# A change to a kernel

A Trainium2 kernel in raw Bass. Each change is traced through the code before it is run; then its result is given, and at the end why.

## The inputs

From the reference program:

~~~python
D_MODEL = 1024
BATCH = 1
SEQ = 512
DEPTH = 2
BLOCK_Q = 128
EPS = 1e-6
SB_HEADS = 8
SB_HEAD_DIM = 64
MLA_HEADS = 8
MLA_Q_LORA = 256
MLA_KV_LORA = 128
MLA_NOPE = 64
MLA_ROPE = 32
MLA_V = 64
ROPE_THETA = 10000.0
DSA_HEADS = 8
DSA_HEAD_DIM = 64
IDX_HEADS = 8
IDX_DIM = 32
TOPK_MAX = 256
REL_BUCKETS = 32
REL_MAX_DIST = 128
N_BRANCH = 3
BRANCH_WIDTH = 512
IN_SIZES = (SB_HEADS * SB_HEAD_DIM, SB_HEADS * SB_HEAD_DIM, SB_HEADS * SB_HEAD_DIM,
            MLA_Q_LORA, MLA_KV_LORA, MLA_ROPE,
            DSA_HEADS * DSA_HEAD_DIM, DSA_HEAD_DIM, DSA_HEAD_DIM,
            IDX_HEADS * IDX_DIM, IDX_DIM, IDX_HEADS,
            BRANCH_WIDTH, BRANCH_WIDTH, BRANCH_WIDTH,
            N_BRANCH * D_MODEL)
D_IN = sum(IN_SIZES)
kernel_name = 'hybrid_sb_mla_dsa_gated_block'
_gather_rows = jax.vmap(lambda a, i: a[i])
_drawn_inputs = setup_inputs
def setup_inputs(seed: int = 0) -> dict:
    key = jax.random.key(seed)
    ks = jax.random.split(key, 17)
    f32 = jnp.float32
    def nrm(k, shape, scale):
        return jax.random.normal(k, shape, f32) * scale
    def gain(k, shape):
        return 1.0 + 0.02 * jax.random.normal(k, shape, f32)
    x = jax.random.normal(ks[0], (BATCH, SEQ, D_MODEL), f32)
    offset = jax.random.randint(ks[1], (BATCH, 1), 0, 1024, dtype=jnp.int32)
    positions = offset + jnp.arange(SEQ, dtype=jnp.int32)[None, :]
    return {
        'x': x,
        'positions': positions,
        'norm_g': gain(ks[2], (DEPTH, D_MODEL)),
        'w_in': nrm(ks[3], (DEPTH, D_MODEL, D_IN), D_MODEL ** -0.5),
        'mla_q_norm_g': gain(ks[4], (DEPTH, MLA_Q_LORA)),
        'mla_kv_norm_g': gain(ks[5], (DEPTH, MLA_KV_LORA)),
        'mla_w_uq': nrm(ks[6], (DEPTH, MLA_Q_LORA, MLA_HEADS * (MLA_NOPE + MLA_ROPE)), MLA_Q_LORA ** -0.5),
        'mla_w_ukv': nrm(ks[7], (DEPTH, MLA_KV_LORA, MLA_HEADS * (MLA_NOPE + MLA_V)), MLA_KV_LORA ** -0.5),
        'mla_q_g': gain(ks[8], (DEPTH, MLA_NOPE + MLA_ROPE)),
        'mla_k_g': gain(ks[9], (DEPTH, MLA_NOPE + MLA_ROPE)),
        'dsa_q_g': gain(ks[10], (DEPTH, DSA_HEAD_DIM)),
        'dsa_k_g': gain(ks[11], (DEPTH, DSA_HEAD_DIM)),
        'rel_bias': nrm(ks[12], (REL_BUCKETS, DSA_HEADS), 0.5),
        'gate_b': nrm(ks[13], (DEPTH, N_BRANCH, D_MODEL), 0.02),
        'w_branch': nrm(ks[14], (DEPTH, N_BRANCH, BRANCH_WIDTH, D_MODEL), BRANCH_WIDTH ** -0.5),
        'w_out': nrm(ks[15], (DEPTH, D_MODEL, D_MODEL), D_MODEL ** -0.5),
    }
def setup_inputs(seed=0):
    import zlib
    import numpy as np
    out = dict(_drawn_inputs(seed))
    spreads = {}
    factors = {'norm_g': 3.956,
     'mla_q_norm_g': 8.0,
     'mla_kv_norm_g': 8.0,
     'mla_q_g': 8.0,
     'mla_k_g': 8.0,
     'dsa_q_g': 8.0,
     'dsa_k_g': 8.0,
     'gate_b': 8.0}
    for name, (base, spread) in spreads.items():
        noise = np.random.default_rng([zlib.crc32(name.encode()), seed]).standard_normal(out[name].shape)
        drawn = base * np.exp(spread * noise) if base else spread * noise
        out[name] = __import__('jax').numpy.asarray(drawn.astype(out[name].dtype))
    for name, factor in factors.items():
        out[name] = (out[name] * factor).astype(out[name].dtype)
    return out
~~~

## The kernel

This version passes the check below. Parts that the changes do not touch are left out, as marked.

~~~python
from contextlib import ExitStack
import math
import numpy as np
import concourse.bass as bass
from concourse import mybir
ALU = mybir.AluOpType
ACT = mybir.ActivationFunctionType
F32 = mybir.dt.float32
F32R = mybir.dt.float32r
BF16 = mybir.dt.bfloat16
I32 = mybir.dt.int32
AX_X = mybir.AxisListType.X
P = 128
D = 1024
S = 512
DEPTH = 2
KT = D // P
ST = S // P
HEADS = 8
# ... lines 20 to 29 left out
SIZES = dict(sa_q=512, sa_k=512, sa_v=512, c_q=Q_LORA, c_kv=KV_LORA, k_pe=ROPE, ds_q=512, ds_k=HD,
             ds_v=HD, ix_q=HEADS * IDX_DIM, ix_k=IDX_DIM, ix_w=HEADS, z=3 * BW, g=3 * D)
# ... lines 32 to 52 left out
def constants():
# ... lines 54 to 57 left out
    ones = np.ones((P, P))
    per_head = (r[:, None] // HD == r[None, :] // HD) * 1.0
    first_qk = (r[:, None] < QK) * np.ones((P, P))
    big_eye = eye * -MASKED
    causal = np.where(r[None, :] > r[:, None], -1.0, 0.0)
    mats = np.concatenate([eye, suffix, all_later, ones, per_head, first_qk], 1)
# ... lines 64 to 90 left out
INDEX_UNITS = [(h, t) for h in range(HEADS) for t in range(1, ST)]
N_STICK = HEADS * ST
N_SOFT = 2 * HEADS * ST
# ... lines 94 to 105 left out
STEPS = N_STICK // 2
# ... lines 107 to 124 left out
        self.sem, self.name, self.known, self.layer = sem, name, known, layer
        self.n, self.events = 0, {}
    def tick(self, *event, by=1):
        self.n += by
        self.events[self.layer.l, event] = self.n
        return self.sem, by
# ... lines 131 to 134 left out
    def at(self, *event):
        return self.of(self.layer.l, *event)
# ... lines 137 to 140 left out
def build(nc, x, positions, norm_g, w_in, q_norm_g, kv_norm_g, w_uq, w_ukv, mla_q_g, mla_k_g,
          dsa_q_g, dsa_k_g, rel_bias, gate_b, w_branch, w_out, consts, out, bias_dram, known):
    signals = {}
    layer = Layer()
    ctx = ExitStack()
    with ctx:
# ... lines 147 to 154 left out
        def place(name, shape, dt, at=None):
# ... lines 156 to 165 left out
        eye, suffix_f, all_later_f, ones, per_head, first_qk = (
# ... lines 167 to 173 left out
        cos_sin = sb("cos_sin", [P, S])
# ... lines 175 to 190 left out
        ds_k = sb("ds_k", [P, S])
        ds_v = sb("ds_v", [P, ST, HD])
        ix_w = sb("ix_w", [P, ST, HEADS])
        score = sb("score", [P, STRIPS])
        chosen_at = cursor[0]
        chosen = sb("chosen", [P, STRIPS], BF16)
        sa_q_at = cursor[0]
        sa_q = sb("sa_q", [P, 4, S])
        sa_k = sb("sa_k", [P, 4, S])
        sa_v_at = cursor[0]
        sa_v = sb("sa_v", [P, ST, BW])
        tile_bytes = S * 4
        q_head = place("q_head", [P, 2, S], F32, sa_q_at)[0]
        q_rs = place("q_rs", [P, S], F32, sa_q_at + 2 * tile_bytes)[0]
        kp_sq = place("kp_sq", [P, S], F32, sa_q_at + 3 * tile_bytes)[0]
        k_head = place("k_head", [P, K_RING, S], F32, sa_q_at + 4 * tile_bytes)[0]
        v_b = place("v_b", [P, ST, BW], F32, sa_v_at)[0]
        y_dsa = place("y_dsa", [P, 4, S], F32, sa_v_at)[0]
        lora_at = cursor[0]
        cq_hi = sb("cq_hi", [P, 2, S], F32R)
        cq_lo = sb("cq_lo", [P, 2, S], F32R)
        ckv_hi = sb("ckv_hi", [P, S], F32R)
        ckv_lo = sb("ckv_lo", [P, S], F32R)
        bias = place("bias", [P, 2, STRIPS], F32, lora_at)[0]
        norm_at = cursor[0]
        norm_sq = sb("norm_sq", [P, S])
# ... lines 217 to 223 stand in the diff
        sp_hi, at = place("sp_hi", [P, 2, STRIPS], F32R, at)
        gain_row = place("gain_row", [P, D], F32, at)[0]
        stick_a, end = place("stick_a", [P, 2, S], F32, at)
        probs, at = place("probs", [P, PR, S], F32, tmp_at)
        probs_even, at = place("probs_even", [P, STRIPS], F32, at)
        probs_odd, at = place("probs_odd", [P, ODD, S], F32, at)
        probs_dsa = place("probs_dsa", [P, DSA_RING, S], F32, sa_q_at)[0]
        ix_q_hi, at = place("ix_q_hi", [P, 2, S], F32R, tmp_at)
        ix_q_lo, at = place("ix_q_lo", [P, 2, S], F32R, at)
        ix_k, at = place("ix_k_parts", [P, S], F32R, at)
        ix_relu, at = place("ix_relu", [P, 3, S], F32, at)
        ix_k_low, at = place("ix_k_low", [2 * IDX_DIM, S], F32R, at)
        assert at <= end, at - end
        ix_q = place("ix_q_parts", [P, HEADS, S], F32R, y_at)[0]
        soft4 = place("soft4", [P, S], F32, chosen_at)[0]
        soft = [soft3[:, 0, :], soft3[:, 1, :], soft3[:, 2, :], soft4[:, :]]
        sp_lo = place("sp_lo", [P, 4 * S], F32R, y_at + 4 * S * 4)[0]
        def lo_strip(o, kt, w):
            if o == 0:
                return sp_lo[:, SOFF[kt]:SOFF[kt] + w]
            return sp_lo[:, STRIPS + SOFF[kt] - S:STRIPS + SOFF[kt] - S + w] if kt else sp_tail[:, 0:w]
        cursor[0] = end
        assert cursor[0] <= base + arena_bytes, cursor[0] - base
        br_hi, at = place("br_hi", [P, 4, S], F32R, u_at)
        br_lo, at = place("br_lo", [P, 4, S], F32R, at)
        merged, at = place("merged", [P, KT, S], F32, at)
        assert at <= sa_v_at, (at, sa_v_at)
        gate, at = place("gate", [P, 4, S], F32, sa_v_at + 4 * S * 4)
        z_sig, at = place("z_sig", [P, 2, S], F32, at)
        m_lo, at = place("m_lo", [P, KT, S], F32R, at)
# ... lines 254 to 258 left out
        pos_f, at = place("pos_f", [P, S], F32, norm_at)
        edge, at = place("edge", [P, P], F32, at)
        step_f, at = place("step_w", [P, 32], F32, at)
        prev_f, at = place("prev_w", [P, 32], F32, at)
        step_b, at = place("step_parts", [P, 3, 32], BF16, at)
# ... lines 264 to 273 left out
        bank = [ctx.enter_context(nc.psum_tensor(f"bank{i}", [P, S], F32)) for i in range(8)]
# ... lines 275 to 280 left out
        setup_dve = signal("setup_dve")
# ... lines 282 to 298 left out
        dense = signal("dense")
        act_evac = signal("act_evac")
        dve_evac = signal("dve_evac")
# ... lines 302 to 316 left out
        sp_split = signal("sp_split")
# ... lines 318 to 341 left out
        dense_tiles = (["k_pe", "ix_q0"]
                       + ["sa_q0", "sa_q1", "sa_k0", "sa_k1"] + FILL
                       + ["qh0", "qh1"] + [t for p in range(1, HEADS // 2) for t in (f"kp{p}", f"qh{2 * p}", f"qh{2 * p + 1}")])
# ... lines 345 to 351 left out
        def dbank(tile):
            if tile in ("ix_q1", "kp0"):
                return bank[2]
            if tile.startswith("kp"):
                return bank[TILE["qh0"] % 2]
            if tile.startswith("qh") and tile != "qh0":
                return bank[TILE["qh1"] % 2]
            if tile == "z0_0":
                return bank[6]
            i = TILE[tile] - FIRST_GATE
            return bank[TILE[tile] % 2] if i < 0 else bank[GATE_RING[i % 4]]
        def bank_before(tile):
# ... lines 364 to 366 left out
            if tile.startswith("qh") and tile not in ("qh0", "qh1"):
                return (f"qh{int(tile[2]) - 1}",)
            if i in (FIRST_GATE, FIRST_GATE + 1):
                return f"kp{HEADS // 2 - 1}", f"qh{HEADS - 1}"
# ... lines 371 to 416 left out
        def reach_of(e, g, ready):
# ... lines 418 to 422 left out
            e.tensor_scalar(reach_tile(g)[:, 0:w], pos_f[:, 0:w], edge[:, g:g + 1], 1.0, ALU.is_le, ALU.mult
# ... lines 424 to 436 left out
        def _(sp_eng):
            e = sp_eng
            layer.l = 0
            def pieces(name, l):
# ... lines 441 to 453 left out
                if name == "uq":
                    v = slot[:, 0:2 * 8 * P].rearrange("p (c h n) -> p c h n", c=2, h=HEADS)
                    src = w_uq[l].rearrange("(c p) (h n) -> p c h n", p=P, h=HEADS)
# ... lines 457 to 460 left out
                if name == "ukv":
                    src = w_ukv[l].rearrange("p (h n) -> p h n", h=HEADS)
                    v = slot[:, 0:HEADS * P].rearrange("p (c h n) -> p c h n", c=2, h=HEADS)
# ... lines 464 to 505 left out
            e.wait_ge(*setup_dve.at("steps_zero"))
# ... lines 507 to 517 left out
            def load_gains():
                with nc.allow_non_contiguous_dma(reason="one gain per partition, once"):
# ... lines 520 to 541 left out
            for layer.l in range(DEPTH):
# ... lines 543 to 546 left out
                e.wait_ge(*dense.at(f"qh{HEADS - 1}"))
# ... lines 548 to 562 left out
        def slab_size(name):
            if name == "small":
                return KT * SMALL
            if name == "ukv":
                return HEADS * P
            return KT * 2 * P
        def last_use(name):
# ... lines 570 to 577 left out
            if name == "uq":
                return dense, (f"qh{HEADS - 1}",)
            if name == "ukv":
                return dense, (f"kp{HEADS // 2 - 1}",)
# ... lines 582 to 611 left out
        soft_units = ([("mla", h, t) for h in range(HEADS) for t in range(ST)]
                      + [("dsa", 2 * pair + o, t) for pair in range(HEADS // 2) for t in range(ST) for o in range(2)])
# ... lines 614 to 641 left out
        def _(pe):
# ... lines 643 to 675 left out
            for layer.l in range(DEPTH):
# ... lines 677 to 681 left out
                def tile_bank(tile):
                    if tile == "ix_q1":
                        return dbank(tile)
                    if tile == "kp0":
                        pe.wait_ge(*stick_prob.at(N_STICK - 3))
                        return dbank(tile)
# ... lines 688 to 690 left out
                    return dbank(tile)
# ... lines 692 to 698 left out
                def project(tile, name, a, m, width=2 * P, part=None, rows=slice(0, S)):
                    b = dbank(tile) if part == 1 or rows.stop <= S // 2 else tile_bank(tile)
# ... lines 701 to 730 left out
                for s in range(ST):
                    mm = pe.transpose(bank[WEIGHTS][:, s * IDX_DIM:(s + 1) * IDX_DIM], norm_out[r, s * P:(s + 1) * P], eye[r, r])
# ... lines 733 to 871 left out
                uq = [w[:, SLAB_NO["uq"] % RING, 0:16 * P].rearrange("p (c h n) -> p c h n", c=2, h=HEADS) for w in (w_hi, w_lo)]
                ukv = [w[:, SLAB_NO["ukv"] % RING, 0:HEADS * P] for w in (w_hi, w_lo)]
                def values_b(s):
# ... lines 875 to 880 left out
                    three(b[:, :], [(ckv_hi[:, q], ckv_lo[:, q], ukv[0][:, HEADS * NOPE:], ukv[1][:, HEADS * NOPE:])]
                          ).then_inc(*dense.tick(f"v_b{s}"))
                def prep_q(h):
                    if h == 0:
                        use("uq")
                        pe.wait_ge(*dve_evac.at("c_q1lo"))
                    b = tile_bank(f"qh{h}")
                    three(b[:, :], [(uq[0][:, c, h, :], uq[1][:, c, h, :], cq_hi[:, c, :], cq_lo[:, c, :]) for c in range(2)]
                          ).then_inc(*dense.tick(f"qh{h}"))
# ... lines 890 to 896 left out
                def norm_q(h):
                    pe.wait_ge(*act_evac.at(f"qh{h}sq"))
                    if h >= 2:
                        pe.wait_ge(*act_evac.at(f"qh{h - 1}ln" if h % 2 else f"kp{h // 2}ln"))
                    norm(f"qh{h}", first_qk, q_sq if h else soft[0])
                def norm_k(p):
                    pe.wait_ge(*pool_work.at(f"kp{p}sq"))
                    pe.wait_ge(*act_evac.at(f"qh{2 * p - 1 if p else 0}ln"))
                    norm(f"kp{p}", per_head, kp_sq)
                def norm_tile(tile):
# ... lines 907 to 913 left out
                    pe.wait_ge(*act_evac.at(tile + "sq"))
                    if tile == "c_q0":
                        norm(tile, ones, norm_sq, True, False)
                    elif tile == "c_q1":
                        norm(tile, ones, norm_sq, False, True)
                    elif tile == "ds_k":
                        norm(tile, ones, norm_sq, k=HD)
                    else:
                        norm(tile, ones if tile == "c_kv" else per_head, norm_sq)
                for i in range(STEPS + 2):
                    if i < STEPS:
                        z_of(i)
                    if i == STEPS:
# ... lines 927 to 929 left out
                    if i == STEPS + 1:
# ... lines 931 to 935 left out
                    if 1 <= i <= STEPS:
                        suffix_of(i - 1)
                    if NORM_AT.get(i - 1) == "ds_k":
# ... lines 939 to 941 left out
                        for s in range(ST):
                            mm = pe.transpose(bank[NORM][:, s * HD:(s + 1) * HD], norm_out[r, s * P:(s + 1) * P], eye[r, r])
                        mm.then_inc(*norm_sum.tick("ds_v"))
                    if i == STEPS:
# ... lines 946 to 951 left out
                    if i == STEPS + 1:
                        values_b(1)
                        prep_q(1)
                def s_of(u):
# ... lines 956 to 968 left out
                    if br == "mla":
                        if u == 1:
                            pe.wait_ge(*dve_evac.at("kh1"))
                        if t == 0:
                            pe.wait_ge(*dve_evac.at(f"qh{h}rope"))
                            pe.wait_ge(*pool_work.at(f"kh{h}rope"))
                            pe.wait_ge(*dve_evac.at(f"kh{h}"))
                        pe.matmul(b[:, 0:w], q_head[:, h % 2, q], k_head[:, h % K_RING, 0:w], start=True, stop=True)
# ... lines 977 to 1032 left out
                for i in range(N_MLA):
# ... lines 1034 to 1037 left out
                    if h % 2 == 0 and t == 0 and h + 2 < HEADS:
                        prep_k(h // 2 + 1)
                    if t == 2 and h + 2 < HEADS:
# ... lines 1041 to 1045 left out
                    if h % 2 == 0 and t == 2 and h + 2 < HEADS:
                        norm_k(h // 2 + 1)
                    if t == 3 and h + 2 < HEADS:
# ... lines 1049 to 1051 left out
                def first_z(a, b):
                    if a == 0:
                        use("z0_0")
                        pe.wait_ge(*act_evac.at(f"qh{HEADS - 1}ln"))
                    mm = three(dbank("z0_0")[:, :], [(hslab("z0_0", k, 0, P), hslab("z0_0", k, 0, P, False),
# ... lines 1057 to 1135 left out
        def _(e):
            layer.l = 0
            def stats_of(s):
                sq, ln, rs = (stat[:, i + s:i + s + 1] for i in (0, 4, 8))
                e.wait_ge(*(x_new.before(1, s) if layer.l else x_in[s].at()))
                e.activation(x_sq[:, :], x_sb[:, s, :], ACT.Square, accum_out=sq).then_inc(*x_stat.tick("sq", s))
                e.wait_ge(*x_stat.at("sq", s))
                e.activation(ln, sq, ACT.Ln, bias=stat[:, 60:61], scale=1.0 / D).then_inc(*x_stat.tick("ln", s))
                e.wait_ge(*x_stat.at("ln", s))
                e.activation(rs, ln, ACT.Exp, scale=-0.5).then_inc(*x_stat.tick("rs", s))
# ... lines 1146 to 1158 left out
            e.wait_ge(*setup_dve.at("c0"))
# ... lines 1160 to 1169 left out
            for layer.l in range(DEPTH):
                gain = gains[:, layer.l, :]
# ... lines 1172 to 1174 left out
                e.activation(k_pe_sq[0:32, :], dbank("k_pe")[64:96, :], ACT.Square).then_inc(*act_evac.tick("k_pe low"))
                e.activation(k_pe_sq[64:96, :], dbank("k_pe")[64:96, :], ACT.Square).then_inc(*act_evac.tick("k_pe"))
                if layer.l == 0:
                    e.copy(k_rope[64:P, :], dbank("k_pe")[64:P, :]).then_inc(*act_evac.tick("k_pe raw"))
                    bias_copies(0, 2)
                hi(2)
                def copy_sa(part, j):
                    e.wait_ge(*dense.at(f"{part}{j}"))
                    dst = sa_q if part == "sa_q" else sa_k
                    e.copy(dst[:, j, :], dbank(f"{part}{j}")[:, :]).then_inc(*act_evac.tick(f"{part}{j}"))
# ... lines 1185 to 1242 left out
                    hi(6)
                for s in range(ST):
                    e.wait_ge(*dense.at("sa_v", 1, s))
                    e.copy(sa_v[:, s, :], bank[2 + s][:, :]).then_inc(*act_evac.tick("sa_v", s))
                hi(7)
                def rs_of(tile, n, dst, scale=1.0):
                    e.wait_ge(*norm_sum.at(tile))
                    e.activation(dst, bank[3 if tile == LAST_NORM else NORM][:, :], ACT.Ln, bias=stat[:, 60:61], scale=1.0 / n
                                 ).then_inc(*act_evac.tick(tile + "ln"))
                    e.wait_ge(*act_evac.at(tile + "ln"))
                    b = 0.0 if scale == 1.0 else stat[:, 61:62] if scale == HD ** -0.5 else stat[:, 62:63]
                    e.activation(dst, dst, ACT.Exp, scale=-0.5, bias=b).then_inc(*act_evac.tick(tile + "rs"))
                def sq_q(h):
                    e.wait_ge(*dense.at(f"qh{h}"))
                    if h:
                        e.wait_ge(*norm_sum.at(f"qh{h - 1}"))
                        e.wait_ge(*norm_sum.at(LAST_NORM))
                    else:
                        e.wait_ge(*sp_split.at(N_STICK - 4))
                    e.activation(q_sq[:, :] if h else soft[0], dbank(f"qh{h}")[:, :], ACT.Square
                                 ).then_inc(*act_evac.tick(f"qh{h}sq"))
                def sq_k(p):
                    e.wait_ge(*dense.at(f"kp{p}"))
                    if p:
                        e.wait_ge(*norm_sum.at(f"kp{p - 1}"))
# ... lines 1268 to 1274 stand in the diff
                        e.wait_ge(*dve_evac.at(NORMED[-2]))
                    else:
                        e.wait_ge(*dve_evac.at(f"kh{2 * p - 1}"))
                        e.wait_ge(*pool_work.at(f"kh{2 * p - 1}rope"))
                    rs_of(f"kp{p}", QK, k_rs[:, :])
                def softplus(p):
                    for u, o, pair, kt, w in stick_units(p):
                        v = soft[u % 4][:, 0:w]
                        e.wait_ge(*stick_clip.at(u))
                        e.activation(v, v, ACT.Exp).then_inc(*stick_exp.tick("exp", u))
                        e.wait_ge(*stick_exp.at("exp", u))
                        e.activation(v, v, ACT.Ln, bias=1.0).then_inc(*stick_exp.tick("ln", u))
                def rounded(p, head=None):
                    for u, o, pair, kt, w in stick_units(p):
                        if head not in (None, o):
                            continue
                        e.wait_ge(*sp_masked.at(u))
                        if kt == ST - 1 and pair:
                            e.wait_ge(*stick_sum.at(2 * p - 1))
                        e.copy(sp_hi[:, o, SOFF[kt]:SOFF[kt] + w], soft[u % 4][:, 0:w]).then_inc(*sp_rounded.tick(u))
                def stick_probs(p, head=None):
                    for u, o, pair, kt, w in stick_units(p):
                        if head not in (None, o):
                            continue
                        e.wait_ge(*stick_sum.at(u))
# ... lines 1300 to 1303 left out
                def tile_done(tile):
# ... lines 1305 to 1309 left out
                    if tile == "ds_q2":
                        e.wait_ge(*dve_evac.at("c_q1lo"))
# ... lines 1312 to 1316 left out
                    e.activation(norm_sq[r, :], dbank(tile)[r, :], ACT.Square).then_inc(*act_evac.tick(tile + "sq"))
                    if tile == "c_q0":
                        e.copy(cq_out[0][:, :], dbank(tile)[:, :]).then_inc(*act_evac.tick(tile))
# ... lines 1320 to 1322 left out
                def norm_scale(tile):
# ... lines 1324 to 1333 left out
                    rs_of(tile, n, norm_rs[:, :], HD ** -0.5 if tile.startswith("ds_q") else 1.0)
                for i in range(STEPS):
# ... lines 1336 to 1342 left out
                    if i == STEPS - 1:
# ... lines 1344 to 1352 left out
                    if NORM_AT.get(i) in EARLY and i < STEPS - 1:
# ... lines 1354 to 1361 left out
                    if i == 2:
# ... lines 1363 to 1366 left out
                        e.copy(ckv_hi[:, :], norm_out[:, :]).then_inc(*act_evac.tick("ckv_hi"))
                split_part(STEPS, 0)
                split_part(STEPS, 1)
                tile_done(LAST_NORM)
                sq_q(0)
                stick_probs(STEPS - 1)
# ... lines 1373 to 1396 left out
                for i in range(N_MLA):
# ... lines 1398 to 1402 left out
                    if h % 2 and t == 2 and h + 2 < HEADS:
# ... lines 1404 to 1410 left out
                    if h + 2 < HEADS:
# ... lines 1412 to 1441 left out
                for n in range(3):
                    for m in range(4):
# ... lines 1444 to 1447 left out
                        e.activation(z_sig[:, m % 2, :], dbank(f"z{n}_{m}")[:, :], ACT.Sigmoid).then_inc(*gate_sig.tick("z", n, m))
# ... lines 1449 to 1454 left out
                    for half in range(2):
                        for m in range(4):
# ... lines 1457 to 1461 left out
                            e.activation(gate[:, m, :], dbank(f"g{n}_{mm}")[:, :], ACT.Sigmoid,
                                         bias=gain[:, N_GAINS + g:N_GAINS + 1 + g]).then_inc(*gate_sig.tick(f"g{n}_{mm}"))
# ... lines 1464 to 1491 left out
        def _(e):
            layer.l = 0
            def xn_of(s):
                stats, mine = x_stat, dve_stat
                sq, r0, v, t, r = (stat[:, i + s:i + s + 1] for i in (0, 8, 24, 28, 12))
                e.wait_ge(*stats.at("rs", s))
                e.tensor_scalar(v, sq, 1.0 / D, EPS, ALU.mult, ALU.add).then_inc(*mine.tick("rms v", s))
                e.tensor_tensor(t, r0, r0, ALU.mult).then_inc(*mine.tick("rms t0", s))
                e.wait_ge(*mine.at("rms t0", s))
                e.tensor_tensor(t, t, v, ALU.mult).then_inc(*mine.tick("rms t1", s))
                e.wait_ge(*mine.at("rms t1", s))
                e.tensor_scalar(t, t, -0.5, 1.5, ALU.mult, ALU.add).then_inc(*mine.tick("rms t2", s))
                e.wait_ge(*mine.at("rms t2", s))
                e.tensor_tensor(r, r0, t, ALU.mult).then_inc(*mine.tick("rms r", s))
                e.wait_ge(*mine.at("rms r", s))
                e.wait_ge(*gain_row_in.at())
                e.scalar_tensor_tensor(xn[:, s, :], x_sb[:, s, :], r, gain_row[:, :], ALU.mult, ALU.mult
# ... lines 1509 to 1515 left out
            e.memset(step_f[:, :], 0.0).then_inc(*setup_dve.tick("z0"))
            e.memset(prev_f[:, :], 0.0).then_inc(*setup_dve.tick("steps_zero"))
            e.memset(k_pe_sq[:, :], 0.0).then_inc(*setup_dve.tick("k_pe zero"))
            e.memset(stat[:, 60:61], EPS).then_inc(*setup_dve.tick("c0"))
            e.memset(stat[:, 61:62], math.log(HD ** -0.5)).then_inc(*setup_dve.tick("c1"))
            e.memset(stat[:, 62:63], math.log(QK ** -0.5)).then_inc(*setup_dve.tick("c2"))
# ... lines 1522 to 1528 left out
            xn_of(SEQ[3])
            for s in SEQ[2:]:
                h_lo_of(s)
            e.wait_ge(*pos_in.at("rbp", 3))
            e.tensor_copy(pos_f[:, :], pos_i[:, :]).then_inc(*setup_dve.tick("pos"))
            e.tensor_tensor(step_f[:, :], step_f[:, :], prev_f[:, :], ALU.subtract).then_inc(*setup_dve.tick("steps"))
            e.wait_ge(*setup_dve.at("steps"))
            e.wait_ge(*consts_in.at("mats"))
            for qq in range(4):
                r = slice(32 * qq, 32 * qq + 32)
                e.tensor_scalar(edge[r, :], pos_f[r, qq:S:4], thr[r, :], None, ALU.subtract).then_inc(*setup_dve.tick("edge", qq))
            e.wait_ge(*setup_dve.at("edge", 3))
            e.wait_ge(*take_in.at())
            e.tensor_copy(take[:, :], take_f[:, 2 * P:5 * P]).then_inc(*setup_dve.tick("take"))
            e.tensor_copy(big_eye[:, :], take_f[:, 0:P]).then_inc(*setup_dve.tick("be"))
            e.tensor_copy(causal[:, :], take_f[:, P:2 * P]).then_inc(*setup_dve.tick("ca"))
            reaches(e, 0, 3)
            for layer.l in range(DEPTH):
                gain = gains[:, layer.l, :]
                def ix_q_parts(j):
                    e.wait_ge(*dense.at(f"ix_q{j}"))
                    e.tensor_copy(ix_q_hi[:, j, :], dbank(f"ix_q{j}")[:, :]).then_inc(*dve_evac.tick(f"ix_q{j}hi"))
                    e.wait_ge(*dve_evac.at(f"ix_q{j}hi"))
                    e.tensor_tensor(ix_q_lo[:, j, :], dbank(f"ix_q{j}")[:, :], ix_q_hi[:, j, :].bitcast(F32), ALU.subtract
                                    ).then_inc(*dve_evac.tick(f"ix_q{j}"))
                def first_rope_products():
# ... lines 1555 to 1560 stand in the diff
                                           ALU.mult, ALU.mult).then_inc(*dve_evac.tick("kr2"))
                    e.scalar_tensor_tensor(k_rope[rows, :], k_rope[rows, :], gain[rows, 4:5], cos_sin[rows, :],
                                           ALU.mult, ALU.mult).then_inc(*dve_evac.tick("kr0"))
                def first_rope_sums():
                    rows, low_rows = slice(64, 96), slice(96, P)
                    e.wait_ge(*dve_evac.at("kr0"))
                    e.tensor_tensor(k_rope[low_rows, :], k_rope[rows, :], turns[rows, :], ALU.add).then_inc(*dve_evac.tick("kr1"))
                    e.tensor_tensor(k_rope[rows, :], k_rope[rows, :], turns[rows, :], ALU.add).then_inc(*dve_evac.tick("kr"))
                    e.wait_ge(*dve_evac.at("kr"))
                    e.tensor_copy(k_rope[0:64, :], k_rope[64:P, :]).then_inc(*dve_evac.tick("kr low"))
                e.wait_ge(*dense.at("k_pe"))
                top, low = slice(0, IDX_DIM), slice(IDX_DIM, 2 * IDX_DIM)
                if layer.l == 0:
                    reaches(e, 3, 4)
                e.tensor_copy(ix_k_low[top, :], dbank("k_pe")[top, :]).then_inc(*dve_evac.tick("ix_k hi"))
                e.tensor_scalar(norm_out[low, :], dbank("k_pe")[low, :], HEADS ** -0.5, None, ALU.mult
                                ).then_inc(*dve_evac.tick("ix_w rows"))
                e.wait_ge(*dve_evac.at("ix_k hi"))
                if layer.l == 0:
                    e.wait_ge(*act_evac.at("k_pe raw"))
                e.tensor_tensor(ix_k_low[low, :], dbank("k_pe")[top, :], ix_k_low[top, :].bitcast(F32), ALU.subtract
                                ).then_inc(*dve_evac.tick("ix_k"))
                if layer.l == 0:
                    dve_evac.also("k_pe")
                    reaches(e, 4, 7)
                    reaches(e, 7, 8)
# ... lines 1587 to 1590 left out
                else:
                    split_lo(e, SLABS[2])
                    e.wait_ge(*act_evac.at("k_pe"))
                    b = dbank("k_pe")
                    e.scalar_tensor_tensor(k_rope[64:96, :], b[64:96, :], gain[64:96, 4:5], cos_sin[64:96, :],
                                           ALU.mult, ALU.mult).then_inc(*dve_evac.tick("kr0"))
                    e.scalar_tensor_tensor(norm_out[64:96, :], b[96:P, :], gain[96:P, 4:5], cos_sin[96:P, :],
                                           ALU.mult, ALU.mult).then_inc(*dve_evac.tick("k_pe"))
                e.wait_ge(*ix_taken.at("weights"))
                e.tensor_copy(ix_w[:, :, :], bank[WEIGHTS][:, 0:ST * IDX_DIM].rearrange("p (s n) -> p s n", s=ST)[:, :, 0:HEADS]
# ... lines 1601 to 1607 left out
                else:
# ... lines 1609 to 1619 left out
                    e.tensor_copy(sums_r[:, :], mats[:, P:3 * P]).then_inc(*setup_dve.tick("sums"))
                for u, (h, t) in enumerate(INDEX_UNITS):
# ... lines 1622 to 1633 left out
                    if layer.l and u == 16:
                        e.wait_ge(*dve_evac.at("k_pe"))
                        e.tensor_tensor(k_rope[96:P, :], k_rope[64:96, :], norm_out[64:96, :], ALU.add).then_inc(*dve_evac.tick("kr1"))
                        e.tensor_tensor(k_rope[64:96, :], k_rope[64:96, :], norm_out[64:96, :], ALU.add).then_inc(*dve_evac.tick("kr"))
# ... lines 1638 to 1640 left out
                    dst, src, wt = score[:, OFF[t]:OFF[t] + w], ix_relu[:, u % 3, 0:w], ix_w[:, t, h:h + 1]
                    e.wait_ge(*ix_relu_done.at(u))
                    if h == 0:
                        e.tensor_scalar(dst, src, wt, None, ALU.mult).then_inc(*score_sum.tick(u))
                    else:
                        e.wait_ge(*score_sum.at(u - 3))
                        e.scalar_tensor_tensor(dst, src, wt, dst, ALU.mult, ALU.add).then_inc(*score_sum.tick(u))
                if layer.l:
                    split_lo(e, SLABS[5])
                    split_lo(e, SLABS[6])
                def topk_step(n):
                    rnd, t = n // (2 * (ST - 1)), 1 + n % (ST - 1)
                    if rnd >= TOPK // 8:
                        return
                    row, best = score[:, OFF[t]:OFF[t] + P * (t + 1)], stat[:, 32 + 8 * (t - 1):40 + 8 * (t - 1)]
                    if n // (ST - 1) % 2 == 0:
                        if rnd == 0:
                            e.wait_ge(*score_masked.at(t))
                        else:
                            e.wait_ge(*topk.at("replace", rnd - 1, t))
                        e.max(best, row).then_inc(*topk.tick("max", rnd, t))
                    else:
                        e.wait_ge(*topk.at("max", rnd, t))
                        e.match_replace(row, best, row, TAKEN).then_inc(*topk.tick("replace", rnd, t))
                gain_of = {"c_kv": 0, "ds_k": 6, "c_q0": 1, "c_q1": 2}
                def normed(tile, dst, rs):
# ... lines 1667 to 1681 stand in the diff
                        e.wait_ge(*logits.at(4 * (h - K_RING) + 3))
                    r, g = (slice(0, NOPE), 4) if h % 2 == 0 else (slice(HD, P), 7)
                    e.scalar_tensor_tensor(k_head[0:NOPE, h % K_RING, :], dbank(f"kp{h // 2}")[r, :], gain[r, g:g + 1],
                                           k_rs[r, :], ALU.mult, ALU.mult).then_inc(*dve_evac.tick(f"kh{h}"))
                def clip(p):
                    for u, o, pair, kt, w in stick_units(p):
                        e.wait_ge(*stick_z.at(u))
                        if p >= 2:
                            e.wait_ge(*sp_split.at(u - 4))
                        e.tensor_scalar(soft[u % 4][:, 0:w], bank[2 + u % 4][:, 0:w], STICK_SCALE, CLIP, ALU.mult, ALU.min
                                        ).then_inc(*stick_clip.tick(u))
                def no_less(p):
                    for u, o, pair, kt, w in stick_units(p):
                        v = soft[u % 4][:, 0:w]
                        e.wait_ge(*stick_exp.at("ln", u))
                        e.scalar_tensor_tensor(v, bank[2 + u % 4][:, 0:w], STICK_SCALE, v, ALU.mult, ALU.max
                                               ).then_inc(*stick_sp.tick(u))
                def rest(p):
                    for u, o, pair, kt, w in stick_units(p):
                        e.wait_ge(*sp_rounded.at(u))
                        e.tensor_tensor(lo_strip(o, kt, w), soft[u % 4][:, 0:w],
                                        sp_hi[:, o, SOFF[kt]:SOFF[kt] + w].bitcast(F32), ALU.subtract).then_inc(*sp_split.tick(u))
                def split_part(i, part):
                    if i in SPLIT_AT:
                        split_lo(e, SPLIT_AT[i], part)
                def norm_product(tile):
                    if tile == "c_q0":
                        return
                    e.wait_ge(*act_evac.at(tile + "rs"))
                    if tile == "c_kv":
                        normed(tile, norm_out[:, :], norm_rs[:, :])
                    elif tile == "ds_k":
                        top, low, b = slice(0, HD), slice(HD, P), dbank(tile)
                        e.scalar_tensor_tensor(ds_k[top, :], b[top, :], gain[top, 6:7], norm_rs[top, :], ALU.mult, ALU.mult
                                               ).then_inc(*dve_evac.tick("ds_k even"))
                        e.scalar_tensor_tensor(ds_k[low, :], b[top, :], gain[top, 6:7], norm_rs[top, :], ALU.mult, ALU.mult
                                               ).then_inc(*dve_evac.tick("ds_k odd"))
                        e.wait_ge(*pool_work.at("ckv_lo"))
                        e.tensor_copy(norm_out[low, :], b[low, :]).then_inc(*dve_evac.tick("ds_k"))
                    elif tile == "c_q1":
                        normed("c_q0", cq_out[0][:, :], norm_rs[:, :])
                        normed("c_q1", cq_out[1][:, :], norm_rs[:, :])
                    else:
                        normed(tile, ds_q[:, int(tile[-1]), :], soft[1] if tile == LAST_NORM else norm_rs[:, :])
# ... lines 1726 to 1728 left out
                for i in range(STEPS):
                    clip(i)
                    if i == STEPS - 1:
                        norm_product(NORM_AT[i])
                    topk_step(4 * i)
                    topk_step(4 * i + 1)
                    no_less(i)
                    if i == CQ_SPLIT:
                        for c in range(2):
                            e.wait_ge(*act_evac.at(f"cq_hi{c}"))
                            e.tensor_tensor(cq_lo[:, c, :], cq_out[c][:, :], cq_hi[:, c, :].bitcast(F32), ALU.subtract
                                            ).then_inc(*dve_evac.tick(f"c_q{c}lo"))
                    if i >= 5 and i % ST == 1:
                        stick_out((i - 5) // ST)
                    split_part(i, 0)
                    if i == 0:
                        split_lo(e, SLABS[7])
                    if NORM_AT.get(i) in EARLY and i < STEPS - 1:
                        norm_product(NORM_AT[i])
                    rest(i)
                    if i in NORM_AT and NORM_AT[i] not in EARLY:
                        norm_product(NORM_AT[i])
                    split_part(i, 1)
                    if NORM_AT.get(i - 1) == "ds_k":
                        e.wait_ge(*norm_sum.at("ds_v"))
                        e.tensor_copy(ds_v[:, :, :], bank[NORM][:, 0:ST * HD].rearrange("p (s n) -> p s n", s=ST)
# ... lines 1755 to 1764 stand in the diff
                head_k(0)
                head_k(1)
                for n in range(4 * STEPS + 4, 4 * STEPS + 8):
                    topk_step(n)
                def inverse(u):
                    e.wait_ge(*probs_exp.at(u))
                    if u >= 4:
                        e.wait_ge(*probs_normed.at(u - 4))
                    e.reciprocal(stat[:, 24 + u % 4:25 + u % 4], stat[:, 20 + u % 4:21 + u % 4]).then_inc(*row_inv.tick(u))
                def turned_mla(u):
                    w = P * (soft_units[u][2] + 1)
                    e.wait_ge(*probs_turned.at(u))
                    if turned_before(u) is not None:
                        e.wait_ge(*pv_done.at("soft", turned_before(u)))
                    e.tensor_copy(turned(u), t_bank(u)[:, 0:w]).then_inc(*probs_t_ready["mla"].tick(u))
                for i in range(N_MLA):
                    br, h, t = soft_units[i]
                    w = P * (t + 1)
                    negated = stat[:, 16 + i % 4:17 + i % 4]
                    e.wait_ge(*logits.at(i))
                    if i >= 4:
                        e.wait_ge(*probs_exp.at(i - 4))
                    e.tensor_reduce(negated, s_bank(i)[:, 0:w], AX_X, ALU.max, negate=True).then_inc(*row_max.tick(i))
                    if i:
                        inverse(i - 1)
                    if i < N_MLA - ST:
                        topk_step(4 * (STEPS + 2) + i)
                    elif i < N_MLA - 1:
                        tt = i - (N_MLA - ST) + 1
                        r = slice(OFF[tt], OFF[tt] + P * (tt + 1))
                        e.wait_ge(*topk.at("replace", TOPK // 8 - 1, tt))
                        e.tensor_scalar(chosen[:, r], score[:, r], TAKEN, 1.0, ALU.is_equal, ALU.subtract
# ... lines 1797 to 1802 stand in the diff
                        head_k(h + 2)
                    if h % 2 and h + 2 < HEADS and t == 1:
                        head_k(h + 2)
                inverse(N_MLA - 1)
                for j in range(DSA_STEPS):
                    for u, o, h, t in dsa_units(j):
                        w = P * (t + 1)
                        negated, top = stat[:, 16 + u % 4:17 + u % 4], stat[:, 12 + u % 4:13 + u % 4]
                        e.wait_ge(*logits.at(u))
                        e.wait_ge(*probs_exp.at(u - 4))
                        e.wait_ge(*bias_in[o][t].at(h))
                        e.wait_ge(*probs_turned.at(u - PR))
                        e.tensor_tensor_reduce(out=probs[:, u % PR, 0:w], in0=s_bank(u)[:, 0:w],
                                               in1=bias[:, o, OFF[t]:OFF[t] + w], scale=1.0, scalar=TAKEN,
                                               op0=ALU.add, op1=ALU.max, accum_out=top).then_inc(*row_max.tick("max", u))
                        e.wait_ge(*row_max.at("max", u))
                        e.tensor_scalar(negated, top, -1.0, None, ALU.mult).then_inc(*row_max.tick(u))
                    for i in (N_MLA + 2 * j, N_MLA + 2 * j + 1):
                        if i - T_LAG < N_MLA:
                            turned_mla(i - T_LAG)
                    for u, o, h, t in dsa_units(j):
                        inverse(u)
                    if j in LO_Z:
                        split_lo(e, *LO_Z[j])
                ups = 0
                nxt = SLAB_NO["z0_0"] + 2
                for n in range(3):
                    for m in range(4):
# ... lines 1831 to 1834 left out
                        e.tensor_tensor(zs, zs, dbank(tile)[:, :], ALU.mult).then_inc(*branch.tick(tile + "z"))
# ... lines 1836 to 1840 left out
                        e.tensor_tensor(yt, yt, zs, ALU.mult).then_inc(*branch.tick(tile + "y"))
# ... lines 1842 to 1847 left out
                    for half in range(2):
                        split_lo(e, SLABS[nxt])
                        nxt += 1
                        for m in range(4 * half, 4 * half + 4):
# ... lines 1852 to 1857 left out
                            if n == 0:
                                e.tensor_tensor(merged[:, m, :], gate[:, m % 4, :], b[:, :], ALU.mult).then_inc(*merge.tick("sum", ups))
                            else:
                                g = gate[:, m % 4, :]
                                e.tensor_tensor(g, g, b[:, :], ALU.mult).then_inc(*up_gated.tick(ups))
# ... lines 1863 to 1901 left out
        def _(e):
            layer.l = 0
            hi_rows = slice(64, P)
            def angles(e):
# ... lines 1906 to 1908 left out
                e.tensor_scalar(ang[hi_rows, :], pos_f[hi_rows, :], inv_freq[hi_rows, :], 1.0, ALU.mult, ALU.mult
# ... lines 1910 to 1915 left out
                e.tensor_scalar(stat[hi_rows, 58:59], phase[hi_rows, :], 1.0 / tau, 1.0, ALU.mult, ALU.mult
# ... lines 1917 to 1919 left out
                e.tensor_scalar(turns[hi_rows, :], ang[hi_rows, :], 1.0 / tau, 1.0, ALU.mult, ALU.mult
                                ).then_inc(*angle_step.tick("t0"))
                step("t0")
                e.tensor_scalar(turns[hi_rows, :], turns[hi_rows, :], stat[hi_rows, 58:59], 1.0, ALU.add, ALU.mult
                                ).then_inc(*angle_step.tick("t1"))
                step("t1")
                e.tensor_scalar(turns[hi_rows, :], turns[hi_rows, :], magic, 1.0, ALU.add, ALU.mult).then_inc(*angle_step.tick("t2"))
                step("t2")
                e.tensor_scalar(turns[hi_rows, :], turns[hi_rows, :], magic, 1.0, ALU.subtract, ALU.mult).then_inc(*angle_step.tick("t3"))
                step("t3")
                for i, c in enumerate((c1, c2, c3)):
                    e.tensor_scalar(turned_by[hi_rows, :], turns[hi_rows, :], -c, 1.0, ALU.mult, ALU.mult
# ... lines 1932 to 1936 left out
                e.tensor_scalar(ang[hi_rows, :], ang[hi_rows, :], phase[hi_rows, :], 1.0, ALU.add, ALU.mult).then_inc(*angle_step.tick("r3"))
# ... lines 1938 to 1943 left out
            e.wait_ge(*setup_dve.at("steps"))
# ... lines 1945 to 1951 left out
            e.wait_ge(*setup_dve.at("edge", 3))
            reaches(e, 0, GROUPS, pool=True)
            angles(e)
            for layer.l in range(DEPTH):
                def lo(s):
                    split_lo(e, SLABS[s])
                n_ix = 3 * HEADS
# ... lines 1959 to 1969 left out
                for i in range(STEPS + 1):
                    if i % ST == 1:
                        mask_probs(i - 1)
                    if i < STEPS:
# ... lines 1974 to 1980 left out
                    if i == 2:
                        e.wait_ge(*act_evac.at("ckv_hi"))
                        e.tensor_tensor(ckv_lo[:, :], norm_out[:, :], ckv_hi[:, :].bitcast(F32), ALU.subtract
                                        ).then_inc(*pool_work.tick("ckv_lo"))
                def rope_k(h):
                    r = slice(0, 64) if h % 2 == 0 else slice(64, P)
                    e.wait_ge(*act_evac.at(f"kp{h // 2}rs"))
                    if h >= K_RING:
                        e.wait_ge(*logits.at(4 * (h - K_RING) + 3))
                    e.tensor_tensor(k_head[64:P, h % K_RING, :], k_rope[r, :], k_rs[r, :], ALU.mult
                                    ).then_inc(*pool_work.tick(f"kh{h}rope"))
                    e.wait_ge(*pool_work.at(f"kh{h}rope"))
                def squares_k(p):
                    e.wait_ge(*act_evac.at(f"kp{p}sq"))
                    e.tensor_tensor(kp_sq[:, :], kp_sq[:, :], k_pe_sq[:, :], ALU.add).then_inc(*pool_work.tick(f"kp{p}sq"))
                    e.wait_ge(*pool_work.at(f"kp{p}sq"))
# ... lines 1997 to 2000 left out
                for i in range(N_SOFT + 1):
                    if i:
# ... lines 2003 to 2005 left out
                        e.tensor_scalar(probs[:, u % PR, 0:w], probs[:, u % PR, 0:w], stat[:, 24 + u % 4:25 + u % 4], 1.0,
                                        ALU.mult, ALU.mult).then_inc(*probs_normed.tick(u))
                    if i < N_SOFT:
                        br, h, t = soft_units[i]
                        if br == "mla" and h + 2 < HEADS and h % 2 == 0 and t == 0:
# ... lines 2011 to 2013 left out
                        if br == "mla" and h + 2 < HEADS and t == (1 if h % 2 else 3):
# ... lines 2015 to 2023 left out
def program(nc, arrays, known):
    args = [nc.dram_tensor(n, a.shape, mybir.dt.from_np(a.dtype), kind="ExternalInput").ap() for n, a in arrays.items()]
    out = nc.dram_tensor("out_dram", (1, S, D), F32, kind="ExternalOutput").ap()
    bias_dram = nc.dram_tensor("bias_dram", (HEADS, S, S), F32).ap()
# ... lines 2028 to 2038 left out
~~~

## The check

Each version is built for the chip and then run in the instruction-level simulator with its race detector on. The run must end, and the outputs must be finite and agree with the reference within bounds. A version can fail by a data race, a semaphore race, a deadlock, NaN or inf, wrong values, a read of memory that it has not written, or a refusal by the build. The simulator fills memory that was never written with NaN and refuses most reads of bytes that still belong to an earlier tile. The race detector takes semaphore waits and drains, with what follows from them, as order. Queue order serves between TensorE's matmuls and transposes, except in the row-tile case below; on another engine it does not order a compute instruction's write after an earlier compute instruction's read, whatever the distance. It also counts as data races, when nothing orders them, two engines on one PSUM bank and 32-partition quadrant, reads included; two matmuls from different row tiles of one tiling mode into one bank and quadrant; and two Pool instructions in which different Q7 cores both read or both write the same 16 partitions, the cores being counted from each operand's start partition. A wait on an engine's compute instruction covers its earlier compute instructions. Most reads of SBUF or PSUM bytes last written under another tensor's name are refused, padding included.

## Change 1, to the kernel above

~~~diff
--- before.py
+++ after.py
@@ -217,7 +217,7 @@
         norm_rs = sb("norm_rs", [P, S])
         norm_out = sb("norm_out", [P, S])
         cq_out = [norm_out, norm_sq]
-        q_sq, k_rs = norm_sq, norm_rs
+        q_sq, k_rs, q_turn = norm_sq, norm_rs, norm_out
         LAST_NORM = FILL[-1]
         tmp_at = cursor[0]
         soft3, at = place("soft", [P, 3, S], F32, tmp_at)
@@ -1268,7 +1268,7 @@
                     e.activation(kp_sq[:, :], dbank(f"kp{p}")[:, :], ACT.Square).then_inc(*act_evac.tick(f"kp{p}sq"))
                 def rs_q(h):
                     if h:
-                        e.wait_ge(*dve_evac.at(f"qh{h - 1}"))
+                        e.wait_ge(*dve_evac.at(f"qh{h - 1}rope"))
                     rs_of(f"qh{h}", QK, q_rs[:, :], QK ** -0.5)
                 def rs_k(p):
                     if p == 0:
@@ -1555,6 +1555,7 @@
                     rows, low_rows = slice(64, 96), slice(96, P)
                     e.wait_ge(*cos_done.at("sin"))
                     e.wait_ge(*gains_in.at("b", DEPTH - 1, 2))
+                    e.memset(cos_sin[0:64, :], 1.0).then_inc(*setup_dve.tick("cs ones"))
                     e.tensor_scalar(cos_sin[64:P, :], ang[64:P, :], sign[64:P, :], None, ALU.mult).then_inc(*setup_dve.tick("cs"))
                     e.wait_ge(*setup_dve.at("cs"))
                     e.scalar_tensor_tensor(turns[rows, :], k_rope[low_rows, :], gain[low_rows, 4:5], cos_sin[low_rows, :],
@@ -1667,15 +1668,19 @@
                     g = gain_of.get(tile, 5)
                     src = dst if tile == "c_q0" else dbank(tile)[:, :]
                     e.scalar_tensor_tensor(dst, src, gain[:, g:g + 1], rs, ALU.mult, ALU.mult).then_inc(*dve_evac.tick(tile))
-                def head_q(h):
-                    e.wait_ge(*act_evac.at(f"qh{h}rs"))
+                def turn_q(h):
+                    e.wait_ge(*act_evac.at(f"qh{h}sq"))
+                    if h == 0:
+                        e.wait_ge(*dve_evac.at("q_turn"))
                     if h >= 2:
                         e.wait_ge(*logits.at(4 * (h - 2) + 3))
-                    e.scalar_tensor_tensor(q_head[:, h % 2, :], dbank(f"qh{h}")[:, :], gain[:, 3:4], q_rs[:, :],
-                                           ALU.mult, ALU.mult).then_inc(*dve_evac.tick(f"qh{h}"))
+                    e.tensor_tensor(q_head[:, h % 2, :], dbank(f"qh{h}")[:, :], q_turn[:, :], ALU.mult
+                                    ).then_inc(*dve_evac.tick(f"qh{h}"))
+                def head_q(h):
                     e.wait_ge(*dve_evac.at(f"qh{h}"))
-                    qr = q_head[64:P, h % 2, :]
-                    e.tensor_tensor(qr, qr, cos_sin[64:P, :], ALU.mult).then_inc(*dve_evac.tick(f"qh{h}rope"))
+                    e.wait_ge(*act_evac.at(f"qh{h}rs"))
+                    e.tensor_tensor(q_head[:, h % 2, :], q_head[:, h % 2, :], q_rs[:, :], ALU.mult
+                                    ).then_inc(*dve_evac.tick(f"qh{h}rope"))
                 def head_k(h):
                     e.wait_ge(*act_evac.at(f"kp{h // 2}rs"))
                     if h >= K_RING:
@@ -1755,10 +1760,17 @@
                                       ).then_inc(*dve_evac.tick("ds_v"))
                     topk_step(4 * i + 2)
                     topk_step(4 * i + 3)
+                if layer.l == 0:
+                    e.wait_ge(*setup_dve.at("cs ones"))
+                    e.wait_ge(*setup_dve.at("cs"))
+                e.wait_ge(*dve_evac.at("c_q1lo"))
+                e.tensor_scalar(q_turn[:, :], cos_sin[:, :], gain[:, 3:4], None, ALU.mult).then_inc(*dve_evac.tick("q_turn"))
                 split_part(STEPS, 0)
                 split_part(STEPS, 1)
                 for n in range(4 * STEPS, 4 * STEPS + 4):
                     topk_step(n)
+                    if n == 4 * STEPS + 1:
+                        turn_q(0)
                 head_q(0)
                 stick_out(3)
                 norm_product(LAST_NORM)
@@ -1797,6 +1809,10 @@
                                         ).then_inc(*topk.tick("chosen", tt))
                     if i >= T_LAG:
                         turned_mla(i - T_LAG)
+                    if i == 0:
+                        turn_q(1)
+                    if t == ST - 1 and h + 2 < HEADS:
+                        turn_q(h + 2)
                     if h + 1 < HEADS and t == (0 if h else 1):
                         head_q(h + 1)
                     if h % 2 == 0 and h + 2 < HEADS and t == 3:
~~~

### Trace

1. Hunks in order.
 - `q_turn` becomes another Python name for `norm_out`.
 - `rs_q(h)` on ScalarE waits for `qh{h-1}rope` instead of `qh{h-1}`, guarding `q_rs`.
 - A VectorE memset fills `cos_sin[0:64, :]` with 1.0, ticking `setup_dve` "cs ones".
 - `head_q` is split. `turn_q(h)` computes `q_head = PSUM qh{h} * q_turn` and ticks `qh{h}`. `head_q(h)` multiplies in place by `q_rs` and ticks `qh{h}rope`.
 - After the STEPS loop, `q_turn = cos_sin * gain[:, 3:4]` is written, ticking `q_turn`. `turn_q(0)` is placed after topk step 4*STEPS+1.
 - In the MLA loop, `turn_q(1)` runs at i=0 and `turn_q(h + 2)` at t=3.

2. Arithmetic. The old result is raw * gain * rs on all rows, then * `cos_sin` on rows 64 to 127. The new result is raw * (cos_sin * gain) * rs, with `cos_sin` equal to 1.0 on rows 0 to 63. Only rounding differs. `norm_q` still sums squares of the raw PSUM tile, so rs is unchanged.

3. Is every row of `cos_sin` written before the full read? Rows 64:P come from the "cs" write and rows 0:64 from the memset, both on VectorE and both under the name `cos_sin`. In layer 0 the read is preceded by `setup_dve.at("cs ones")` and `at("cs")`. In layer 1 those waits have already passed, and no printed line rewrites `cos_sin`. The memset has a disjoint row range, so its neighbours do not conflict. The call site of `first_rope_products` is left out, but it must be on VectorE before the k rope is finished.

4. Does writing `q_turn` destroy live contents of `norm_out`? Its uses are the ix_w rows (transposed by TensorE), c_kv (read by `ckv_hi` and `ckv_lo`), ds_k/ds_v rows (transposed by TensorE), and c_q0.
 - The c_q0 readers are the `cq_hi` copy and the `cq_lo` subtraction. The subtraction waits for `cq_hi{c}`, and the new write waits for `c_q1lo`, which covers c_q0lo. Both readers are done.
 - VectorE waited for `pool_work.at("ckv_lo")`, which itself waited for `ckv_hi`; it waited for `norm_sum.at("ds_v")` and `ix_taken.at("weights")` too.
 All known readers are ordered before the overwrite.

5. Does anything overwrite `q_turn` before `turn_q(7)`? The printed code during MLA writes `norm_sq` (as `q_sq`) and `norm_rs` (as `k_rs`), which are other 2048-byte tiles. The remaining `normed` call, for `LAST_NORM`, writes `ds_q`. `bias` at `lora_at` spans 2*1280*4 = 10240 bytes (strips of 128+256+384+512 = 1280), inside the 12288 bytes of the lora tiles, so it stops short of `norm_at`. `pos_f` and `edge` at `norm_at` are setup data. The soft, probs and ix buffers placed from `tmp_at` on come after `norm_out`. Layer 1 first writes `norm_out` with "ix_w rows" on VectorE. Queue order does not order that write after the read by `turn_q(7)`, but `head_q(7)` waits for `dve_evac.at("qh7")`, the tick of that read. That write is therefore ordered.

6. `q_head` shares the first two tiles of `sa_q`. `turn_q(0)` now writes it after only `qh0sq`, earlier than before. Can a stick z matmul still be reading `sa_q`? With 16 steps and 2 units each, `clip(15)` waits for `stick_z.at(30)` and `at(31)` on this same queue before the loop ends. All z matmuls have completed, so the bytes are free, and `turn_q(0)` writes its whole tile. `turn_q(1)` into the second tile has the same cover.

7. Reuse of `q_head` slots, h=2: `turn_q(2)` at i=3 waits for `logits.at(3)`, the last read of head 0. Middle, h=5: at i=15 it waits for logits 15, the last unit of head 3. Last, h=7: at i=23 it waits for logits 23, the last of head 5. These logits were waited for at the top of the same iteration. Since those matmuls waited for `qh{h-2}rope`, the in-place multiply is ordered as well.

8. In-place step. `head_q(h)` waits for `qh{h}`, the write it reads, and then `qh{h}rs`. Order of calls: turn 0, head 0, turn 1 (i=0), head 1 (i=1), turn 2 (i=3), head 2 (i=4), up to turn 7 (i=23), head 7 (i=24). Each turn precedes its head. TensorE still waits for `qh{h}rope` at t=0.

9. `q_rs`. Its reader is now the instruction ticking `qh{h}rope`, and `rs_q(h+1)` waits for exactly that. Had it kept `qh{h-1}`, Ln could overwrite a scale being read; the changed line closes this. `turn_q` does not touch `q_rs`.

10. PSUM. ScalarE squares the qh bank; `turn_q` waits for `qh{h}sq`, so the two reads do not meet. TensorE refills through `bank_before`, which for qh2 and later names `qh{h-1}`, and that tick stands on the only VectorE read of the bank. `head_q` no longer reads PSUM. The gate tiles wait for `qh7`, again the right tick. The PSUM input plus one SBUF input is legal, and the SBUF pairs all start at partition 0. `gain[:, 3:4]` is an ordinary per-partition scalar.

11. Deadlock at `turn_q(0)`? It needs `qh0sq`, hence dense qh0 and `sp_split.at(28)`. Split 28 came from `rest(14)`. qh0 needs the uq split, and VectorE's share stands before `turn_q(0)`. Its bank, two tiles back, was released by an earlier norm product. The old `head_q(0)` needed all of this plus the norm sum, with only two topk steps standing between the two positions. Those steps feed no other queue at that point. No cycle arises there.

12. Deadlock at `turn_q(1)`, i=0? It needs `qh1sq`, whose waits are norm_sum of qh0 and `LAST_NORM`, and dense qh1. `norm_product(LAST_NORM)` is before the MLA loop, so the bank for qh1 is released. The ScalarE line placing `sq_q(1)` is left out; a cycle would require it to stand after exp(1), which needs row_max(1). The old code needed qh1rs, with another TensorE trip between, by i=1. Nothing printed shows such a late placement.

13. Deadlock at `turn_q(h+2)`, t=3? TensorE's projection appears to belong to the left-out t==2 branch, with its norm at t==3, and the old multiply sat at i=4h+4. The new wait at 4h+3 needs only the projection and square, while row_max(4h+3) and `turned_mla(i - T_LAG)` have already been issued. The shift is one iteration earlier for one stage less. `prep_q(h+2)` needs `qh{h+1}`, issued four iterations earlier. The exact place of `sq_q` on ScalarE is unseen, which leaves a small residue.

14. Weighing. The riskiest new access is the `q_turn` write over `norm_out`, closed by the `c_q1lo` wait, and its late reads are closed by the `qh7` wait in `head_q(7)`. The early write to `q_head` is closed by the `stick_z` waits in `clip(15)`. No fault follows from the printed lines; the unseen placement of `sq_q` is the remaining risk, as a hang. The forecast is a pass.

Verdict before the run: it passes the check (chance of passing: 86 in 100).

### Result

The version passed the check. It also gave the right result on a Trainium2 chip.

## Why change 1 passed

A near version failed with a data race:

~~~text
PsumBankConflict: PSUM bank conflict (core 0): DVE READ(bank0) and the earlier Activation READ(bank0) both use PSUM bank 0, partitions 0-31, and nothing orders them: the earlier instruction is Activation instruction #267 and engine DVE is only synchronized with Activation instructions through #265.
Prior Instruction I-8696 : ACT Activation wait:S[sp_split]>=29 out=[dt.float32@soft_90_set:[[1536, 128], [1, 512]]] in=[dt.float32@bank0_set:[[512, 128], [1, 512]], 0, 1, 0] func=ActivationFunctionType.Square  update:S[act_evac]++1
[cut]
~~~

From that version to this one:

~~~diff
--- before.py
+++ after.py
@@ -1670,5 +1670,5 @@
                     e.scalar_tensor_tensor(dst, src, gain[:, g:g + 1], rs, ALU.mult, ALU.mult).then_inc(*dve_evac.tick(tile))
                 def turn_q(h):
-                    e.wait_ge(*dense.at(f"qh{h}"))
+                    e.wait_ge(*act_evac.at(f"qh{h}sq"))
                     if h == 0:
                         e.wait_ge(*dve_evac.at("q_turn"))
~~~

The easiest place to break is the PSUM read that moved earlier. In the old kernel `head_q` read `dbank(f"qh{h}")` only after `act_evac.at(f"qh{h}rs")`, and that tick comes after ScalarE's square of the same bank. `turn_q` no longer needs rs, so it needs another order against `sq_q`. Its first line, `e.wait_ge(*act_evac.at(f"qh{h}sq"))`, supplies it, and also carries the matmul, because `sq_q` waited for `dense.at(f"qh{h}")`.

The near version waited for `dense.at(f"qh{h}")` alone. TensorE's tick then released ScalarE and VectorE together. The message shows a DVE read of bank0 unordered with an earlier Activation read: a Square into `soft`, waiting for `S[sp_split]>=29`. This matches `sq_q(0)`, which writes `soft[0]` after `sp_split.at(N_STICK - 4)`. VectorE was synchronized only through Activation #265, and the square is #267. The VectorE partner is not named; it is likely `turn_q(0)`.

The deciding rule, in the check and in the Trainium skill's PSUM page, is that two engines may not be in one bank and 32-partition quadrant at once, reads included. By that page, overlapping reads on trn2 raise `PSUM_COLLISION` and mostly return wrong data. The near version on a chip: not run.

The trace in hindsight. The forecast was right. Step 10 decided it: it names the square and `turn_q` as two readers of the qh bank and closes them with the `qh{h}sq` wait, the exact line the near version lacked. Step 14 ranked the write over `norm_out` as riskier, but the bank reads had been closed by then. At least two statements are false, without effect on the verdict. Step 4's list of the uses of `norm_out` leaves out layer 1's k_pe product, written to `norm_out[64:96, :]` and read by the two VectorE adds at index unit 16 (`kr1` and `kr`), so its claim to cover all readers was not complete; the passing run found no race there. Step 13's "four iterations earlier" does not hold for h = 0, where `turn_q(1)` is issued at i = 0, three iterations before `turn_q(2)`. Steps 11 to 13 rested partly on left-out lines: the bank release before qh0, the places of `sq_q(1)` and `sq_q(h + 2)` on ScalarE, and TensorE's t==2 branch. The pass settles those doubts: no cycle forms. It also settles the unseen call site of `first_rope_products` in step 3.

To carry over. When a PSUM read is moved ahead of a wait on another engine's later result, check whether that wait was also what kept it apart from the other engine's read of the same bank; a wait for the matmul alone does not order two readers.
